# Low halves of the FFN weight slabs formed by an accumulating DMA in place of a GpSimd subtract

A Trainium2 kernel in raw Bass, reviewed for correctness before it was run.

## The reference

~~~python
import jax, jax.numpy as jnp
from jax import lax
import numpy as np
D_MODEL = 1024
BATCH = 1
SEQ = 512
DEPTH = 2
CHUNK = 64
REC_CHUNK = 16
Q_BLOCK = 128
N_MEM = 256
EPS = 1e-6
MASK_VALUE = -1e30
LB_FLOOR = 1e-30
MLA_HEADS = 4
MLA_Q_LORA = 256
MLA_KV_LORA = 256
MLA_NOPE = 128
MLA_ROPE = 64
MLA_V = 128
MLA_QK = MLA_NOPE + MLA_ROPE
ROPE_THETA = 10000.0
GLA_HEADS = 4
GLA_DK = 32
GLA_DV = 64
GLA_GATE_RANK = 16
GLA_TAU = 16.0
HGRN_HEADS = 4
HGRN_DK = 64
HGRN_DV = 64
D_MIX = MLA_HEADS * MLA_V + GLA_HEADS * GLA_DV + HGRN_HEADS * HGRN_DV
IN_SIZES = (
    MLA_Q_LORA, MLA_KV_LORA, MLA_ROPE,
    GLA_HEADS * GLA_DK, GLA_HEADS * GLA_DK, GLA_HEADS * GLA_DV,
    GLA_GATE_RANK, GLA_HEADS * GLA_DV,
    HGRN_HEADS * HGRN_DK, HGRN_HEADS * HGRN_DK,
    HGRN_HEADS * HGRN_DV, HGRN_HEADS * HGRN_DV,
)
P_IN = sum(IN_SIZES)
CA_HEADS = 4
CA_HEAD_DIM = 128
D_FF = 2816
CONV_WIDTH = 3
kernel_name = 'hybrid_mla_gla_hgrn2_memory_convglu'
def rms_norm(x, gain):
    xf = x.astype(jnp.float32)
    y = xf * lax.rsqrt(jnp.mean(xf * xf, axis=-1, keepdims=True) + EPS)
    return y.astype(x.dtype) * gain
def rotary(x, cos, sin):
    x1, x2 = jnp.split(x, 2, axis=-1)
    return jnp.concatenate([x1 * cos - x2 * sin, x2 * cos + x1 * sin], axis=-1)
def chunked_gated_recurrence(q, k, v, log_decay):
    B, S, H, DK = q.shape
    DV = v.shape[-1]
    n = S // REC_CHUNK
    def to_chunks(t):
        return t.astype(jnp.float32).reshape(B, n, REC_CHUNK, H, t.shape[-1]).transpose(0, 3, 1, 2, 4)
    qc, kc, vc, gc = to_chunks(q), to_chunks(k), to_chunks(v), to_chunks(log_decay)
    b = jnp.cumsum(gc, axis=3)
    b_last = b[:, :, :, -1:, :]
    causal = jnp.tril(jnp.ones((REC_CHUNK, REC_CHUNK), dtype=jnp.float32))
    rel = b[:, :, :, :, None, :] - b[:, :, :, None, :, :]
    pair_decay = jnp.exp(jnp.minimum(rel, 0.0)) * causal[:, :, None]
    scores = jnp.einsum('bhnid,bhnjd,bhnijd->bhnij', qc, kc, pair_decay)
    o_intra = jnp.einsum('bhnij,bhnjv->bhniv', scores, vc)
    updates = jnp.einsum('bhnjd,bhnjv->bhndv', kc * jnp.exp(b_last - b), vc)
    decays = jnp.exp(b_last[:, :, :, 0, :])
    def step(state, inp):
        decay, upd = inp
        return decay[..., None] * state + upd, state
    init = jnp.zeros((B, H, DK, DV), jnp.float32)
    _, starts = lax.scan(step, init, (jnp.moveaxis(decays, 2, 0), jnp.moveaxis(updates, 2, 0)))
    starts = jnp.moveaxis(starts, 0, 2)
    o_inter = jnp.einsum('bhnid,bhndv->bhniv', qc * jnp.exp(b), starts)
    o = (o_intra + o_inter).transpose(0, 2, 3, 1, 4).reshape(B, S, H, DV)
    return o.astype(v.dtype)
def mla_mixer(q_lat, kv_lat, k_rope, cos, sin, q_lat_norm, w_q_up, kv_lat_norm, w_kv_up, q_norm, k_norm):
    B, S, _ = q_lat.shape
    H = MLA_HEADS
    q = (rms_norm(q_lat, q_lat_norm) @ w_q_up).reshape(B, S, H, MLA_QK)
    kv = (rms_norm(kv_lat, kv_lat_norm) @ w_kv_up).reshape(B, S, H, MLA_NOPE + MLA_V)
    k_nope, v = kv[..., :MLA_NOPE], kv[..., MLA_NOPE:]
    k = jnp.concatenate([k_nope, jnp.broadcast_to(k_rope[:, :, None, :], (B, S, H, MLA_ROPE))], axis=-1)
    q = rms_norm(q, q_norm)
    k = rms_norm(k, k_norm)
    q = jnp.concatenate([q[..., :MLA_NOPE], rotary(q[..., MLA_NOPE:], cos, sin)], axis=-1)
    k = jnp.concatenate([k[..., :MLA_NOPE], rotary(k[..., MLA_NOPE:], cos, sin)], axis=-1)
    n_blocks = S // Q_BLOCK
    q_blocks = jnp.moveaxis(q.reshape(B, n_blocks, Q_BLOCK, H, MLA_QK), 1, 0)
    key_chunk = jnp.arange(S) // CHUNK
    scale = MLA_QK ** -0.5
    def attend(args):
        qb, blk = args
        s = jnp.einsum('bqhd,bkhd->bhqk', qb, k).astype(jnp.float32) * scale
        q_chunk = (blk * Q_BLOCK + jnp.arange(Q_BLOCK)) // CHUNK
        s = jnp.where(key_chunk[None, :] <= q_chunk[:, None], s, MASK_VALUE)
        p = jax.nn.softmax(s, axis=-1).astype(v.dtype)
        return jnp.einsum('bhqk,bkhd->bqhd', p, v)
    out = lax.map(attend, (q_blocks, jnp.arange(n_blocks)))
    return jnp.moveaxis(out, 0, 1).reshape(B, S, H * MLA_V)
def gla_mixer(q, k, v, gate_lr, r, w_gate, b_gate, out_norm):
    B, S, _ = q.shape
    H = GLA_HEADS
    log_alpha = jax.nn.log_sigmoid((gate_lr @ w_gate + b_gate).astype(jnp.float32)) / GLA_TAU
    o = chunked_gated_recurrence(
        q.reshape(B, S, H, GLA_DK) * (GLA_DK ** -0.5),
        k.reshape(B, S, H, GLA_DK),
        v.reshape(B, S, H, GLA_DV),
        log_alpha.reshape(B, S, H, GLA_DK))
    o = rms_norm(o, out_norm) * jax.nn.silu(r.reshape(B, S, H, GLA_DV))
    return o.reshape(B, S, H * GLA_DV)
def hgrn2_mixer(q, f_logit, i, g, lower_bound, out_norm):
    B, S, _ = q.shape
    H = HGRN_HEADS
    z = f_logit.astype(jnp.float32)
    log_f = jnp.logaddexp(jnp.log(jnp.maximum(lower_bound, LB_FLOOR)),
                          jnp.log1p(-lower_bound) + jax.nn.log_sigmoid(z))
    log_f = jnp.minimum(log_f, 0.0)
    one_minus_f = (1.0 - lower_bound) * jax.nn.sigmoid(-z)
    o = chunked_gated_recurrence(
        jax.nn.silu(q).reshape(B, S, H, HGRN_DK) * (HGRN_DK ** -0.5),
        one_minus_f.reshape(B, S, H, HGRN_DK),
        i.reshape(B, S, H, HGRN_DV),
        log_f.reshape(B, S, H, HGRN_DK))
    o = rms_norm(o, out_norm) * jax.nn.silu(g.reshape(B, S, H, HGRN_DV))
    return o.reshape(B, S, H * HGRN_DV)
def memory_cross_attention(h_norm, mem_norm, w_q, w_kv, q_norm, k_norm, w_out):
    B, S, _ = h_norm.shape
    M = mem_norm.shape[1]
    q = (h_norm @ w_q).reshape(B, S, CA_HEADS, CA_HEAD_DIM)
    kv = (mem_norm @ w_kv).reshape(B, M, CA_HEADS, 2 * CA_HEAD_DIM)
    k, v = kv[..., :CA_HEAD_DIM], kv[..., CA_HEAD_DIM:]
    q = rms_norm(q, q_norm)
    k = rms_norm(k, k_norm)
    s = jnp.einsum('bshd,bmhd->bhsm', q, k).astype(jnp.float32) * (CA_HEAD_DIM ** -0.5)
    p = jax.nn.softmax(s, axis=-1).astype(v.dtype)
    o = jnp.einsum('bhsm,bmhd->bshd', p, v).reshape(B, S, CA_HEADS * CA_HEAD_DIM)
    return o @ w_out
def conv_glu_ffn(h_norm, w_in, conv_w, conv_b, w_out):
    gate, up = jnp.split(h_norm @ w_in, 2, axis=-1)
    S = gate.shape[1]
    padded = jnp.pad(gate, ((0, 0), (CONV_WIDTH - 1, 0), (0, 0)))
    conv = conv_b
    for t in range(CONV_WIDTH):
        conv = conv + padded[:, t:t + S, :] * conv_w[t]
    return (jax.nn.silu(conv) * up) @ w_out
def setup_inputs(seed: int = 0) -> dict:
    key = jax.random.key(seed)
    ks = iter(jax.random.split(key, 40))
    f32 = jnp.float32
    out_scale = (2 * DEPTH) ** -0.5
    def dense(shape, fan_in, scale=1.0):
        return jax.random.normal(next(ks), shape, f32) * (scale * fan_in ** -0.5)
    def gain(shape):
        return 1.0 + 0.02 * jax.random.normal(next(ks), shape, f32)
    def small(shape):
        return 0.01 * jax.random.normal(next(ks), shape, f32)
    L = DEPTH
    x = jax.random.normal(next(ks), (BATCH, SEQ, D_MODEL), f32)
    mem = jax.random.normal(next(ks), (BATCH, N_MEM, D_MODEL), f32)
    start = jax.random.randint(next(ks), (BATCH, 1), 0, 4096, dtype=jnp.int32)
    positions = (start + jnp.arange(SEQ, dtype=jnp.int32)[None, :]).astype(jnp.int32)
    return {
        'x': x,
        'mem': mem,
        'positions': positions,
        'norm_mix': gain((L, D_MODEL)),
        'w_in': dense((L, D_MODEL, P_IN), D_MODEL),
        'mla_q_lat_norm': gain((L, MLA_Q_LORA)),
        'w_q_up': dense((L, MLA_Q_LORA, MLA_HEADS * MLA_QK), MLA_Q_LORA),
        'mla_kv_lat_norm': gain((L, MLA_KV_LORA)),
        'w_kv_up': dense((L, MLA_KV_LORA, MLA_HEADS * (MLA_NOPE + MLA_V)), MLA_KV_LORA),
        'mla_q_norm': gain((L, MLA_QK)),
        'mla_k_norm': gain((L, MLA_QK)),
        'gla_w_gate': dense((L, GLA_GATE_RANK, GLA_HEADS * GLA_DK), GLA_GATE_RANK),
        'gla_b_gate': small((L, GLA_HEADS * GLA_DK)),
        'gla_out_norm': gain((L, GLA_DV)),
        'hgrn_lb_logits': 0.1 * jax.random.normal(next(ks), (L, HGRN_HEADS * HGRN_DK), f32),
        'hgrn_out_norm': gain((L, HGRN_DV)),
        'w_mix_out': dense((L, D_MIX, D_MODEL), D_MIX, out_scale),
        'norm_ca': gain((L, D_MODEL)),
        'norm_mem': gain((L, D_MODEL)),
        'w_ca_q': dense((L, D_MODEL, CA_HEADS * CA_HEAD_DIM), D_MODEL),
        'w_ca_kv': dense((L, D_MODEL, 2 * CA_HEADS * CA_HEAD_DIM), D_MODEL),
        'ca_q_norm': gain((L, CA_HEAD_DIM)),
        'ca_k_norm': gain((L, CA_HEAD_DIM)),
        'w_ca_out': dense((L, CA_HEADS * CA_HEAD_DIM, D_MODEL), CA_HEADS * CA_HEAD_DIM, out_scale),
        'norm_ffn': gain((L, D_MODEL)),
        'w_ffn_in': dense((L, D_MODEL, 2 * D_FF), D_MODEL),
        'ffn_conv_w': dense((L, CONV_WIDTH, D_FF), CONV_WIDTH),
        'ffn_conv_b': small((L, D_FF)),
        'w_ffn_out': dense((L, D_FF, D_MODEL), D_FF, out_scale),
    }
def reference(x, mem, positions, norm_mix, w_in, mla_q_lat_norm, w_q_up, mla_kv_lat_norm, w_kv_up,
              mla_q_norm, mla_k_norm, gla_w_gate, gla_b_gate, gla_out_norm, hgrn_lb_logits, hgrn_out_norm,
              w_mix_out, norm_ca, norm_mem, w_ca_q, w_ca_kv, ca_q_norm, ca_k_norm, w_ca_out,
              norm_ffn, w_ffn_in, ffn_conv_w, ffn_conv_b, w_ffn_out):
    gamma = jax.nn.softmax(hgrn_lb_logits.astype(jnp.float32), axis=0)
    lower_bounds = jnp.cumsum(gamma, axis=0) - gamma[0]
    inv_freq = ROPE_THETA ** (-jnp.arange(0, MLA_ROPE, 2, dtype=jnp.float32) / MLA_ROPE)
    ang = positions.astype(jnp.float32)[..., None] * inv_freq
    cos = jnp.cos(ang)[:, :, None, :].astype(x.dtype)
    sin = jnp.sin(ang)[:, :, None, :].astype(x.dtype)
    split_points = np.cumsum(IN_SIZES)[:-1].tolist()
    h = x
    for l in range(DEPTH):
        n = rms_norm(h, norm_mix[l])
        (a_q_lat, a_kv_lat, a_k_rope, b_q, b_k, b_v, b_gate_lr, b_r,
         c_q, c_f, c_i, c_g) = jnp.split(n @ w_in[l], split_points, axis=-1)
        y_a = mla_mixer(a_q_lat, a_kv_lat, a_k_rope, cos, sin, mla_q_lat_norm[l], w_q_up[l],
                        mla_kv_lat_norm[l], w_kv_up[l], mla_q_norm[l], mla_k_norm[l])
        y_b = gla_mixer(b_q, b_k, b_v, b_gate_lr, b_r, gla_w_gate[l], gla_b_gate[l], gla_out_norm[l])
        y_c = hgrn2_mixer(c_q, c_f, c_i, c_g, lower_bounds[l], hgrn_out_norm[l])
        h = h + jnp.concatenate([y_a, y_b, y_c], axis=-1) @ w_mix_out[l]
        h = h + memory_cross_attention(rms_norm(h, norm_ca[l]), rms_norm(mem, norm_mem[l]),
                                       w_ca_q[l], w_ca_kv[l], ca_q_norm[l], ca_k_norm[l], w_ca_out[l])
        h = h + conv_glu_ffn(rms_norm(h, norm_ffn[l]), w_ffn_in[l], ffn_conv_w[l], ffn_conv_b[l], w_ffn_out[l])
    return h
_drawn_inputs = setup_inputs
def setup_inputs(seed=0):
    import zlib
    import numpy as np
    out = dict(_drawn_inputs(seed))
    spreads = {}
    factors = {'norm_mix': 5.178,
     'mla_q_lat_norm': 8.0,
     'mla_kv_lat_norm': 8.0,
     'mla_q_norm': 8.0,
     'mla_k_norm': 8.0,
     'gla_b_gate': 8.0,
     'gla_out_norm': 8.0,
     'hgrn_lb_logits': 8.0,
     'hgrn_out_norm': 8.0,
     'norm_ca': 8.0,
     'norm_mem': 8.0,
     'ca_q_norm': 8.0,
     'ca_k_norm': 8.0,
     'norm_ffn': 4.8,
     'ffn_conv_b': 8.0}
    for name, (base, spread) in spreads.items():
        noise = np.random.default_rng([zlib.crc32(name.encode()), seed]).standard_normal(out[name].shape)
        drawn = base * np.exp(spread * noise) if base else spread * noise
        out[name] = __import__('jax').numpy.asarray(drawn.astype(out[name].dtype))
    for name, factor in factors.items():
        out[name] = (out[name] * factor).astype(out[name].dtype)
    return out
~~~

## The kernel before

This version passed the check below.

Parts that the change does not touch are left out, as marked.

~~~python
def build_trunk(nc, A, out):
    import concourse.bass as bass
    from concourse import mybir
    from contextlib import ExitStack
    import math
    import numpy as np
    f32, f32r, bf16 = mybir.dt.float32, mybir.dt.float32r, mybir.dt.bfloat16
    i32, u8 = mybir.dt.int32, mybir.dt.uint8
    ACT, ALU, AX = mybir.ActivationFunctionType, mybir.AluOpType, mybir.AxisListType
    P = 128
    DEPTH, D, P_IN = A["w_in"].shape
    SEQ = A["x"].shape[1]
    NM = A["mem"].shape[1]
    NT, KD, MT = SEQ // P, D // P, NM // P
    QL, KVL = A["w_q_up"].shape[1], A["w_kv_up"].shape[1]
    NH = 4
    NOPE = VD = P
    QK = A["w_q_up"].shape[2] // NH
    ROPE = QK - NOPE
    GDK, GDV = A["gla_w_gate"].shape[2] // NH, A["gla_out_norm"].shape[1]
    RANK = A["gla_w_gate"].shape[1]
    HDK, HDV = A["hgrn_lb_logits"].shape[1] // NH, A["hgrn_out_norm"].shape[1]
    DFF = A["w_ffn_out"].shape[1]
    CONV = A["ffn_conv_w"].shape[1]
    FC = DFF // P
    FG = 2
    FCG = FC // FG
    EPS, MASKED, TAU, THETA, LB_FLOOR, BLOCK = 1e-6, -1e30, 16.0, 10000.0, 1e-30, 64
    C_QL, C_KVL = 0, QL
    C_ROPE = C_KVL + KVL
    C_BQ = C_ROPE + ROPE
    C_BK = C_BQ + NH * GDK
    C_BV = C_BK + NH * GDK
    C_LR = C_BV + NH * GDV
    C_BR = C_LR + RANK
    C_CQ = C_BR + NH * GDV
    C_CF = C_CQ + NH * HDK
    C_CI = C_CF + NH * HDK
    C_CG = C_CI + NH * HDV
    HALF = D // 2
    ROPE_LR = ROPE + RANK
    V_TOK = NH * GDV - (P - ROPE_LR)
# ... lines 43 to 48 left out
    ROWS = at
# ... lines 50 to 54 left out
    SPREAD = at
# ... lines 56 to 72 left out
    FEATS = [C_CF, C_CF + P, C_CQ, C_CQ + P, C_BQ, C_BK]
    slab(("feat", 0), KD, P, cut(A["w_in"], 0, KD, FEATS[0], P))
    PAIR = 2 * QK
# ... lines 76 to 96 left out
    TOK_COLS = {"bvr": V_TOK + NH * GDV, "cig": 2 * NH * GDV}
# ... lines 98 to 126 left out
        slab(("caq", n), 2, NH * P, cut(A["w_ca_q"], 2 * n, 2, 0, NH * P))
    memory_slabs(1)
    for half in range(2):
        half_of("cao", A["w_ca_out"], NH, half)
    for g in range(FG):
        for c in range(FCG):
            slab(("gate", g, c), KD, P, cut(A["w_ffn_in"], 0, KD, (g * FCG + c) * P, P))
            slab(("up", g, c), KD, P, cut(A["w_ffn_in"], 0, KD, DFF + (g * FCG + c) * P, P))
        for half in range(2):
            half_of(("ffo", g), A["w_ffn_out"], FCG, half, k0=g * FCG)
    NS = len(slabs)
    RAW, SPLIT, SLAB = 3, 3, 1024
    FIRST_K = KD // 2
    with ExitStack() as ctx:
        def sb(name, shape, dt=f32):
            return ctx.enter_context(nc.sbuf_tensor(name, shape, dt))
        h = sb("h", [P, KD, SEQ])
        raw = [sb(f"raw{i}", [P, SLAB]) for i in range(RAW)]
        w_hi = [sb(f"w_hi{i}", [P, SLAB], f32r) for i in range(SPLIT)]
        w_lo = [sb(f"w_lo{i}", [P, SLAB], f32r) for i in range(SPLIT)]
        ident = sb("ident", [P, P])
        ones = sb("ones", [P, P])
        pair_eye = sb("pair_eye", [P, P])
        LEVELS = (2, 4, 8, 16, 32, 64)
        BLOCKS = (1,) + LEVELS
# ... lines 152 to 164 left out
        KB = 1024
        ARENA = 157 * KB
# ... lines 167 to 204 left out
        Q, K = place("Q", R4, [P, 3, SEQ]), place("K", R4 + 6, [P, 3, SEQ])
# ... lines 206 to 230 left out
        junk_v = place("junk_v", R5 + 4, [P, NH, QK], bf16)
        lb_rows = place("lb_rows", R4 + 0, [DEPTH * 2, P])
        lb_t = place("lb_t", R4 + 1, [P, 8, 2, DEPTH])
        pos_i = place("pos_i", R4 + 2, [P, NT], i32)
        pos_f = place("pos_f", R4 + 3, [P, NT])
        ang = place("ang", R4 + 4, [P, NT, ROPE // 2])
        turns_i = place("turns_i", R4 + 5, [P, NT, ROPE // 2], i32)
        turns = place("turns", R4 + 6, [P, NT, ROPE // 2])
        over = place("over", R4 + 7, [P, NT, ROPE // 2])
        freq = place("freq", R4 + 8, [P, ROPE // 2])
        pairs = place("pairs", R4 + 9, [P, len(LEVELS), P // 2])
        pb = [ctx.enter_context(nc.psum_tensor(f"bank{i}", [P, 512], f32)) for i in range(8)]
        names = """lo_split hi_split slab_used spread_in mem_in rows_t gains_ready chain_v chain_a chain_p
            hT_mm h_in h_sq_done h_sq_sum r_cols_mm hk_mm hk_evac x_hi_done x_lo_done r_done r_diag_done r_mm r_bc_done
            lat_mm lat_evac lat_sq_done lat_sq_sum lat_hi_done lat_lo_done lat_ss_mm r_lat_done
            rope_mm rope_lr_done rope_t rope_evac q_mm q_evac k_mm k_evac v_mm v_evac qk_ss qk_r qk_done qkT_mm qkT_evac
            feat_mm feat_evac f_sig q_silu tok_mm tok_evac gate_mm gate_exp gate_min gate_done
            score_mm score_max score_exp probs_done probsT_mm probsT_evac pv_mm pv_hi pv_lo
            qk_prod pair_prod diag_mm diag_evac decays_done scores_base q_level k_level sweep_mm swept khat_t khat_evac u_mm state_done o_mm o_sq_done o_evac o_ss o_r o_done yT_mm yT_hi yT_lo
            proj_mm h_added mem_r memT_mm m_hi_done m_lo_done ckv_mm ckv_evac ck_ss ck_r ck_done ckT_mm ckT_evac
            cq_mm cq_evac cq_ss cq_r cqT_mm cqT_evac
            ffn_mm gate_ready sg_done sg_scaled cig_half silu_done act_ready a_hi_done a_lo_done lbT first_rest_in first_hi first_lo zeroed qx_done q_scaled
            nope_in sq_done tab_done kr_done identity_done constants_made bounds_done nope_done pos_in logits_in mix_rows_in rows_in pairs_made logits_shifted logits_exp angles_done tables_done""".split()
        S = {n: ctx.enter_context(nc.semaphore(n)) for n in names}
        raw_in = [ctx.enter_context(nc.semaphore(f"raw_in{i}")) for i in range(RAW)]
        x_in = [ctx.enter_context(nc.semaphore(f"x_in{t}")) for t in range(NT)]
        stored = ctx.enter_context(nc.semaphore("stored"))
        def gain_of(layer, name, n):
            c = rows_of[name][0] + n
            return gains_all[:, layer, c:c + 1]
        def spread_col(name):
            c, n = spread_of[name]
            return spread[:, c:c + n]
        def nope_of(tok, t):
            return tok[:, t, :].rearrange("p (r y) -> p r y", r=2)[:, :, 0:2 * NOPE].rearrange("p r (h x) -> p r h x", h=2)
        def rope_of(tok, t):
            return tok[:, t, :].rearrange("p (r y) -> p r y", r=2)[:, :, 2 * NOPE:PAIR].rearrange("p r (h x) -> p r h x", h=2)
        def chain(eng, sem):
# ... lines 269 to 274 left out
        MLA_GROUPS, CA_GROUPS = ((0, 1), (2,), (3,)), ((0, 1), (2, 3))
        MLA_ITEMS = NH * len(MLA_GROUPS)
        H_ADDS = 2 * NT
        ATT, R_MIX, R_CA, R_FFN, R_LAT, R_MEM = 0, 128, 140, 152, 164, 180
        R_CK, R_CQ = 186, 210
        R_QK, R_O, R_KR = 260, 420, 548
        DIAG = 516
        FLIGHT = 3
        def pv_after(base):
            return FLIGHT + (2 if base else 1)
        FOURS = (tuple(range(4)), tuple(range(4, 8)))
        PROJ_BANKS = ((FOURS[1], FOURS[0]), ((2, 3, 4, 5), (0, 1, 6, 7)), (FOURS[1], FOURS[0]), (FOURS[0], FOURS[1]))
        MLA_BANKS, CA_BANKS = ((0, 1), (2,), (3,)), ((4, 5, 3), (6, 7), (0, 1))
        CIG_UNITS = {1: 4, **{i: 1 for i in range(3, 15)}}
        EXPANDS = 9
        SWEEP_UNITS = (2, 1, 1, 1, 1, 2)
        MIX_UNITS = {"k_hat": 2, "o": 4, "y": 2}
        U_BANKS, O_BANKS = (3, 0, 1), (2, 3, 0, 1)
        def block_decay(m, rows_, f):
            n = SEQ // m
            if m <= 2:
                return (decay if m == 1 else decay_m)[rows_, f, 0:n]
            return decay_x[rows_, f, SEQ // 2 - 2 * n:SEQ // 2 - n]
        def odd_blocks(a, m):
            return a.rearrange("p f (b two m) -> p f b two m", two=2, m=m)[:, :, :, 1, :]
        PER_LAYER = dict(
            lo_split=NS, hi_split=NS, spread_in=16 * (1 + len(spread_of)), mem_in=16 * MT, zeroed=7, pair_prod=1, lat_sq_sum=2, tab_done=8,
            qk_prod=1, scores_base=2 * NT, decays_done=len(BLOCKS), k_level=2 * len(BLOCKS), h_sq_done=3 * KD, h_sq_sum=3, r_cols_mm=2, rope_mm=1, lat_mm=4,
            r_mm=2, feat_mm=len(FEATS), lat_ss_mm=1, rope_t=1, q_mm=2 * NT, k_mm=NT, v_mm=NT, tok_mm=2 * NT, qkT_mm=4 * NT,
            gate_mm=1, diag_mm=2, score_mm=20, probsT_mm=20, pv_mm=2 * NH, sweep_mm=4 * len(LEVELS), khat_t=3, u_mm=NT - 1,
            o_mm=NT, yT_mm=4, proj_mm=8 * NT, memT_mm=KD // 2, ckv_mm=2 * MT, cq_mm=NT, ckT_mm=2, cqT_mm=NT, ffn_mm=2 * FC,
            x_hi_done=3 * KD, cig_half=1, r_done=2, lat_sq_done=4, lat_hi_done=4, r_lat_done=1, rope_evac=1, q_evac=2 * NT, sq_done=2 * NT,
            k_evac=NT, v_evac=NT, qk_r=2 * NT, tok_evac=2 * NT, f_sig=1, q_silu=1, qkT_evac=4 * NT, gate_exp=1, gate_done=1,
            diag_evac=2, score_exp=20, probsT_evac=20, pv_hi=2 * NH, qx_done=2 * len(LEVELS), khat_evac=3, o_sq_done=NT, o_evac=NT, o_r=NT,
            yT_hi=4, sg_done=1, sg_scaled=NT, mem_r=1, m_hi_done=KD, ckv_evac=2 * MT, ck_r=1, cq_evac=NT, ckT_evac=2, cqT_evac=NT, cq_r=NT,
            silu_done=2 * FC, a_hi_done=FC, x_lo_done=3 * KD, r_bc_done=2, lat_evac=4, rope_lr_done=1,
            lat_lo_done=4, feat_evac=len(FEATS), qk_ss=2 * NT, qk_done=2 * NT, kr_done=1, q_scaled=1, gate_min=1, score_max=20,
            probs_done=20, q_level=2 * len(LEVELS) + 4, pv_lo=2 * NH, swept=4 * len(LEVELS), state_done=NT - 1, o_ss=NT,
            o_done=NT, yT_lo=4, h_added=8 * NT, m_lo_done=KD, ck_ss=1, ck_done=1, cq_ss=NT, gate_ready=FC, act_ready=FC,
# ... lines 314 to 316 left out
        with nc.Block() as block:
            arrivals, total = [], [0] * RAW
            @block.sync
            def _(sp):
                def x_tile(t):
                    sp.dma_start(x_tok[:, t, :], A["x"][0, t * P:(t + 1) * P, :]).then_inc(x_in[t], 16)
                def small_rows():
                    for name, (r0, n) in rows_of.items():
# ... lines 325 to 327 left out
                        src = src.rearrange("l t (c p) -> (t c) l p", p=P) if len(src.shape) == 3 else \
                            src.rearrange("l (c p) -> c l p", p=P)
                        sp.dma_start(rows[r0 - KD:r0 - KD + n, :, :], src).then_inc(S["rows_in"], 16)
                    for i, name in enumerate(("mla_q_norm", "mla_k_norm")):
                        sp.dma_start(nope_gains[:, i, :], A[name][:, 0:NOPE].rearrange("l p -> p l"),
# ... lines 333 to 335 left out
                for layer in range(DEPTH):
                    for i, (nk, cols, src) in enumerate(slabs):
                        gi = layer * NS + i
                        if i == slab_at["q_up", 0]:
                            sp.dma_start(w_gate[ROPE:ROPE_LR, :], A["gla_w_gate"][layer]).then_inc(S["spread_in"], 16)
                            for name, (c, n) in spread_of.items():
                                sp.dma_start(spread[:, c:c + n], A[name][layer].partition_broadcast(P)
                                             ).then_inc(S["spread_in"], 16)
                        if i == slab_at["mix", 1, 0]:
                            sp.wait_ge(S["pv_mm"], past(layer, "pv_mm") + NH)
                            sp.wait_ge(S["gate_done"], past(layer, "gate_done") + 1)
                            sp.wait_ge(S["probsT_mm"], past(layer, "probsT_mm") + MLA_ITEMS)
                            sp.wait_ge(S["sweep_mm"], past(layer, "sweep_mm") + 4 * len(LEVELS))
                            for m in range(MT):
                                sp.dma_start(mem_tok[:, m, :], A["mem"][0, m * P:(m + 1) * P, :]).then_inc(S["mem_in"], 16)
                        if gi >= RAW:
                            sp.wait_ge(S["lo_split"], gi - RAW + 1)
                        for dst, part in src(layer, raw[gi % RAW]):
                            if gi == 0:
                                sp.dma_start(dst[:, 0:FIRST_K, :], part[:, 0:FIRST_K, :]).then_inc(raw_in[0], 16)
                                x_tile(NT - 1)
                                sp.dma_start(dst[:, FIRST_K:KD, :], part[:, FIRST_K:KD, :]).then_inc(S["first_rest_in"], 16)
                            else:
                                sp.dma_start(dst, part).then_inc(raw_in[gi % RAW], 16)
                            total[gi % RAW] += 16
                        arrivals.append(total[gi % RAW])
                        if gi == 0:
                            small_rows()
                for half in range(2):
                    for t in range(NT):
                        sp.wait_ge(S["h_added"], DEPTH * PER_LAYER["h_added"] - NT * (2 - half) + t + 1)
                        c = slice(half * HALF, (half + 1) * HALF)
                        sp.dma_start(out[0, t * P:(t + 1) * P, c], h_tok[:, t, c]).then_inc(stored, 16)
                sp.wait_ge(stored, 16 * 2 * NT)
            def block_decays(pool, layer):
                pool.wait_ge(S["qkT_mm"], past(layer, "qkT_mm") + 4 * NT)
# ... lines 372 to 377 left out
            def pair_products(pool, layer):
# ... lines 379 to 381 left out
                even, odd = [a[:, :, :, 0] for a in pairs_of_], [a[:, :, :, 1] for a in pairs_of_]
                pool.tensor_tensor(even[0], odd[1], even[2], ALU.mult).then_inc(S["pair_prod"], 1)
                pool.wait_ge(S["pair_prod"], past(layer, "pair_prod") + 1)
                for f in (slice(0, 1), slice(1, 3)):
                    pool.tensor_tensor(even[2][:, f], even[2][:, f], odd[3][:, f], ALU.mult).then_inc(S["k_level"], 1)
# ... lines 387 to 393 left out
            def score_bases(pool, layer):
                pool.wait_ge(S["cig_half"], past(layer, "cig_half") + 1)
                for x in range(2):
                    pool.memset(Qx[x][0][:, :, :], 0.0).then_inc(S["zeroed"], 1)
                pool.wait_ge(S["diag_evac"], past(layer, "diag_evac") + 2)
                for x in range(2):
                    score_base(pool, x)
            def recurrences(pool, layer):
                pool.wait_ge(S["score_mm"], past(layer, "score_mm") + MLA_ITEMS)
                pool.memset(state[:, :, :], 0.0).then_inc(S["zeroed"], 1)
                pool.wait_ge(S["tok_mm"], past(layer, "tok_mm") + 2 * NT)
                for x in range(2):
                    pool.memset(Qx[x][1][:, :, :], 0.0).then_inc(S["zeroed"], 1)
                for li, m in enumerate(LEVELS):
                    for x, f in enumerate((slice(0, 1), slice(1, 3))):
# ... lines 409 to 420 left out
            def _(pool):
# ... lines 422 to 442 left out
                    link(pool.affine_select(out=level, in_=level, compare_op=ALU.is_ge, fill=0.0, base=0,
                                            pattern=[[-2 * m, c], [0, m]], channel_multiplier=1))
                    pool.affine_select(out=level, in_=level, compare_op=ALU.is_ge, fill=0.0, base=m - 1,
                                       pattern=[[2 * m, c], [0, m]], channel_multiplier=-1).then_inc(S["pairs_made"], 1)
                for layer in range(DEPTH):
                    for i, (nk, cols, _) in enumerate(slabs):
                        gi, n, c0 = layer * NS + i, nk * cols, 0
                        if gi == 0:
                            c0 = FIRST_K * P
                            pool.wait_ge(S["first_hi"], 1)
                            pool.tensor_tensor(w_lo[0][:, 0:c0], raw[0][:, 0:c0], w_hi[0][:, 0:c0].bitcast(f32), ALU.subtract
                                               ).then_inc(S["first_lo"], 1)
                        pool.wait_ge(S["hi_split"], gi + 1)
                        pool.tensor_tensor(w_lo[gi % SPLIT][:, c0:n], raw[gi % RAW][:, c0:n],
                                           w_hi[gi % SPLIT][:, c0:n].bitcast(f32), ALU.subtract).then_inc(S["lo_split"], 1)
                        if 2 <= gi < 2 + len(LEVELS):
                            pairs_of(gi - 2)
                        if i == SPLIT - 1:
                            for half in range(2):
                                pool.memset(qT_r[:, 2 * half:2 * half + 2, :], 0.0).then_inc(S["zeroed"], 1)
                        if i == slab_at["kv_up", 1]:
                            pool.wait_ge(S["spread_in"], past(layer, "spread_in") + 16 * (1 + len(spread_of)))
                            pool.wait_ge(S["tables_done"], 2)
                            for z, name in enumerate(("mla_q_norm", "mla_k_norm")):
                                g1, g2 = (spread_col(name)[:, x:x + ROPE // 2].unsqueeze(1).to_broadcast([P, NT, ROPE // 2])
                                          for x in (NOPE, NOPE + ROPE // 2))
                                for j, (g_, table) in enumerate(((g1, cos), (g2, sin), (g2, cos), (g1, sin))):
                                    pool.tensor_tensor(rot_tab[:, 4 * z + j], table[:, :, :], g_, ALU.mult
                                                       ).then_inc(S["tab_done"], 1)
                        if i == slab_at["feat", 0]:
                            pool.wait_ge(S["lat_sq_done"], past(layer, "lat_sq_done") + 4)
                            for n in range(2):
                                pool.tensor_tensor(lat_sq[:, 2 * n, :], lat_sq[:, 2 * n, :], lat_sq[:, 2 * n + 1, :], ALU.add
                                                   ).then_inc(S["lat_sq_sum"], 1)
                        if i == slab_at["cig", 0]:
                            pool.wait_ge(S["qkT_mm"], past(layer, "qkT_mm") + 4 * NT)
# ... lines 479 to 490 left out
            def _(pe):
                def turn_rows(src, n):
                    for l in range(DEPTH):
                        mm = pe.transpose(pb[6][:, l * P:l * P + n], src[0:n, l, :], ident[0:n, 0:n])
                    mm.then_inc(S["rows_t"], 1)
                pe.wait_ge(S["identity_done"], 1)
                pe.wait_ge(S["logits_in"], 16)
                pe.transpose(pb[7][:, 0:2 * DEPTH], lb_rows[:, :], ident[0:2 * DEPTH, 0:2 * DEPTH]).then_inc(S["lbT"], 1)
                freed[7] = (S["bounds_done"], 1)
                freed[6] = (S["gains_ready"], 1)
                for layer in range(DEPTH):
                    def mark(ins, sem):
                        ins.then_inc(sem, 1)
                        count[id(sem)] = count.get(id(sem), 0) + 1
                        return sem, count[id(sem)]
                    def claim(b):
                        if b in freed:
                            pe.wait_ge(*freed[b])
                    def use(name):
                        nk, cols, _ = slabs[slab_at[name]]
                        i = layer * NS + slab_at[name]
                        pe.wait_ge(S["lo_split"], i + 1)
                        return [w[i % SPLIT][:, 0:nk * cols].rearrange("p (k c) -> p k c", k=nk) for w in (w_hi, w_lo)]
                    def product(o, a, b, first, last, after=lambda p: None):
                        (ah, al), (bh, bl) = a, b
                        pe.matmul(o, ah, bh, start=first, stop=False)
                        after(0)
                        pe.matmul(o, ah, bl, start=False, stop=False)
                        after(1)
                        mm = pe.matmul(o, al, bh, start=False, stop=last)
                        after(2)
                        return mm
                    def turn_x(k, t, b):
                        if t == 0:
# ... lines 525 to 694 left out
                    X = (x_hi, x_lo)
                    feature_chunk(("feat", 0), 0, 0, S["feat_mm"], (S["feat_evac"], past(layer, "feat_evac") + 1))
                    claim(1)
                    pe.wait_ge(S["lat_sq_sum"], past(layer, "lat_sq_sum") + 2)
                    for n in range(2):
                        for t in range(NT):
# ... lines 701 to 710 left out
                    L = (lat_hi, lat_lo)
# ... lines 712 to 716 left out
                    for n in range(1, len(FEATS)):
                        feature_chunk(("feat", n), n % 4, 0, S["feat_mm"], (S["feat_evac"], past(layer, "feat_evac") + n + 1))
                        if n == 2:
                            claim(7)
                            pe.wait_ge(S["spread_in"], past(layer, "spread_in") + 16 * (1 + len(spread_of)))
                            mark(pe.matmul(pb[7][:, :], w_gate[ROPE:ROPE_LR, :], rope_lr[ROPE:ROPE_LR, :], start=True, stop=True), S["gate_mm"])
                            freed[7] = (S["gate_min"], past(layer, "gate_min") + 1)
# ... lines 724 to 757 left out
                    def diagonals(pair, p):
                        if p == 0:
                            claim(3)
                            if pair:
                                pe.wait_ge(S["pair_prod"], past(layer, "pair_prod") + 1)
                            else:
                                pe.wait_ge(S["qk_prod"], past(layer, "qk_prod") + 1)
# ... lines 765 to 781 left out
                    pe.wait_ge(S["v_evac"], past(layer, "v_evac") + NT)
                    pe.wait_ge(S["zeroed"], past(layer, "zeroed") + 2)
                    def mla_score(o, hd, t, n):
                        pe.matmul(o, qT_n[:, hd, t * P:(t + 1) * P], kT_n[:, hd, 0:n], start=True, stop=False)
# ... lines 786 to 877 left out
                    YA, YB = (ya_hi, ya_lo), (yb_hi, yb_lo)
                    token_group([("mix", 0, n) for n in range(2, 4)], FOURS[1], HALF, YB, 0, lambda k: (S["yT_lo"], past(layer, "yT_lo") + k + 1),
                                S["proj_mm"], (S["h_added"], past(layer, "h_added")), opened=True, turned=True)
                    def memory_turned():
                        pe.wait_ge(S["mem_in"], past(layer, "mem_in") + 16 * MT)
                        for c in range(KD // 2):
                            claim(4 + c)
# ... lines 885 to 957 left out
            def _(act_):
# ... lines 959 to 968 left out
                def gains_in(r0, r1, n):
                    act_.wait_ge(S["rows_t"], n)
                    act_.activation(gains_all[:, :, r0:r1], pb[6][:, 0:DEPTH * P].rearrange("p (l r) -> p l r", l=DEPTH)[:, :, 0:r1 - r0],
                                    ACT.Copy).then_inc(S["gains_ready"], 1)
                    act_.wait_ge(S["gains_ready"], n)
                gains_in(0, KD, 1)
                act_.wait_ge(S["constants_made"], 1)
                for layer in range(DEPTH):
                    def split_through(i):
                        while nsplit[0] <= min(i, DEPTH * NS - 1):
                            k = nsplit[0]
                            n = slabs[k % NS][0] * slabs[k % NS][1]
                            act_.wait_ge(raw_in[k % RAW], arrivals[k])
                            if k >= SPLIT:
                                act_.wait_ge(*released[k - SPLIT])
                            act_.activation(w_hi[k % SPLIT][:, 0:n], raw[k % RAW][:, 0:n], ACT.Copy).then_inc(S["hi_split"], 1)
                            nsplit[0] += 1
                    def ahead(name):
                        split_through(layer * NS + slab_at[name] + SPLIT - 1)
                    def inverse_rms(dst, tmp, ss, n, done):
                        link(act_.activation(tmp, ss, ACT.Ln, bias=eps_c[:, 0:1], scale=1.0 / n))
                        act_.activation(dst, tmp, ACT.Exp, scale=-0.5).then_inc(done, 1)
                    LOG_EXP = "natural_log_exp_and_others"
                    def norm(w, name, ks):
                        for k in ks:
                            act_.wait_ge(S["h_added"], past(layer, "h_added") + (w - 1 if w < 3 else 3) * H_ADDS + k + 1)
                            act_.activation(x_hi[:, k, :], h[:, k, :], ACT.Copy,
                                            scale=gain_of(layer + w // 3, name, k)).then_inc(S["x_hi_done"], 1)
                        for k in ks:
                            act_.activation(h_sq[:, k, :], h[:, k, :], ACT.Square).then_inc(S["h_sq_done"], 1)
# ... lines 999 to 1001 left out
                    def r_of_rows(n):
                        act_.wait_ge(S["r_mm"], past(layer, "r_mm") + n + 1)
                        inverse_rms(r_bc[:, :], r_bc[:, :], pb[4][:, :], D, S["r_bc_done"])
                    def attend(base, banks, groups, n_keys, scale, pT, pr, y, turns_first, between):
                        score_banks, turn_banks, pv_banks = banks
                        n_groups = len(groups)
# ... lines 1008 to 1051 left out
                    if layer == 0:
                        c = FIRST_K * P
                        act_.wait_ge(raw_in[0], 16)
                        act_.activation(w_hi[0][:, 0:c], raw[0][:, 0:c], ACT.Copy).then_inc(S["first_hi"], 1)
                        for k in range(KD):
                            act_.wait_ge(S["hT_mm"], k + 1)
                            act_.activation(x_hi[:, k, :], pb[k][:, :], ACT.Copy, scale=gain_of(0, "norm_mix", k)).then_inc(S["x_hi_done"], 1)
                            if k == 1:
                                act_.wait_ge(S["first_rest_in"], 16)
                                act_.activation(w_hi[0][:, c:], raw[0][:, c:], ACT.Copy).then_inc(S["hi_split"], 1)
                                nsplit[0] = 1
                            if k == KD - 3:
# ... lines 1064 to 1086 left out
                    for n in range(4):
# ... lines 1088 to 1090 left out
                        g_ = gain_of(layer, "mla_q_lat_norm", n) if n < 2 else gain_of(layer, "mla_kv_lat_norm", n - 2)
                        act_.activation(lat_hi[:, n, :], lat[:, n, :], ACT.Copy, scale=g_).then_inc(S["lat_hi_done"], 1)
                    ahead(("feat", 0))
                    act_.wait_ge(S["lat_ss_mm"], past(layer, "lat_ss_mm") + 1)
# ... lines 1095 to 1100 left out
                    for n in range(2):
                        ahead(("q_up", n))
                        for t in range(NT):
                            act_.wait_ge(S["q_mm"], past(layer, "q_mm") + NT * n + t + 1)
                            act_.activation(q_tok[:, t, n * 2 * QK:(n + 1) * 2 * QK], pb[4 * n + t][:, 0:2 * QK], ACT.Copy,
                                            scale=small[:, R_LAT + 8 + t:R_LAT + 9 + t]).then_inc(S["q_evac"], 1)
                    act_.wait_ge(S["lat_ss_mm"], past(layer, "lat_ss_mm") + 1)
                    for t in range(NT):
# ... lines 1109 to 1111 left out
                    for t in range(NT):
                        act_.wait_ge(S["k_mm"], past(layer, "k_mm") + t + 1)
                        act_.activation(nope_of(k_tok, t), pb[t][:, :].rearrange("p (r h x) -> p r h x", r=2, h=2), ACT.Copy,
                                        scale=small[:, R_LAT + 12 + t:R_LAT + 13 + t]).then_inc(S["k_evac"], 1)
                    ahead(("kv_up", 1))
                    for t in range(NT):
                        act_.wait_ge(S["v_mm"], past(layer, "v_mm") + t + 1)
                        act_.activation(v_tok[:, t, :], pb[4 + t][:, :], ACT.Copy,
                                        scale=small[:, R_LAT + 12 + t:R_LAT + 13 + t]).then_inc(S["v_evac"], 1)
                    for t in range(NT):
                        act_.wait_ge(S["k_evac"], past(layer, "k_evac") + t + 1)
# ... lines 1123 to 1127 left out
                    for t in range(NT):
                        c = R_QK + 4 * t
                        act_.wait_ge(S["qk_ss"], past(layer, "qk_ss") + t + 1)
                        link(act_.activation(small[:, c + 96:c + 100], small[:, c + 64:c + 68], ACT.Ln, bias=eps_c[:, 2:3]))
                        act_.activation(small[:, c + 128:c + 132], small[:, c + 96:c + 100], ACT.Exp, scale=-0.5).then_inc(S["qk_r"], 1)
                    for t in range(NT):
                        ahead(("feat", t + 2))
# ... lines 1135 to 1143 left out
                    act_.wait_ge(S["gate_min"], past(layer, "gate_min") + 1)
                    act_.activation(decay[:, 0, :], decay[:, 0, :], ACT.Exp, scale=1.0 / TAU).then_inc(S["gate_done"], 1)
                    def qkT(z, ts):
                        dn, dr = ((qT_n, qT_r), (kT_n, kT_r))[z]
                        for t in ts:
                            b = 2 * (t % 2)
                            act_.wait_ge(S["qkT_mm"], past(layer, "qkT_mm") + 2 * (z * NT + t) + 1)
                            act_.activation(dn[:, :, t * P:(t + 1) * P], pb[b][:, :].rearrange("p (h q) -> p h q", h=NH),
                                            ACT.Copy, scale=gain_of(layer, "mla_qk_nope", 0) if z else 1.0).then_inc(S["qkT_evac"], 1)
                            act_.wait_ge(S["qkT_mm"], past(layer, "qkT_mm") + 2 * (z * NT + t) + 2)
                            two = pb[b + 1][:, 0:2 * P].rearrange("p (r q) -> p r q", r=2)
# ... lines 1155 to 1174 left out
                    for t in range(NT):
                        act_.wait_ge(S["tok_mm"], past(layer, "tok_mm") + t + 1)
                        act_.activation(bv_tok[:, t, 0:V_TOK], pb[4 + t][:, 0:V_TOK], ACT.Copy, scale=r_mix(t))
                        act_.activation(sg_tok[:, t, 0:256], pb[4 + t][:, V_TOK:V_TOK + 256], ACT.Silu, scale=r_mix(t)).then_inc(S["tok_evac"], 1)
                    act_.preload_act_table_set(LOG_EXP)
                    ahead(("cig", 0))
                    def attention_between(i):
# ... lines 1182 to 1192 left out
                        if i == EXPANDS:
                            act_.wait_ge(S["zeroed"], past(layer, "zeroed") + 4)
                            act_.wait_ge(S["q_level"], past(layer, "q_level") + 4)
                        if EXPANDS <= i < EXPANDS + NH:
# ... lines 1197 to 1201 left out
                    def recurrent_values(ts):
                        for t in ts:
                            act_.wait_ge(S["tok_mm"], past(layer, "tok_mm") + NT + t + 1)
                            act_.activation(ci_tok[:, t, :], pb[4 + t][:, 0:256], ACT.Copy, scale=r_mix(t))
                            act_.activation(sg_tok[:, t, 256:512], pb[4 + t][:, 256:512], ACT.Copy, scale=r_mix(t)).then_inc(S["tok_evac"], 1)
                    recurrent_values((0, 1))
                    for li, m in enumerate(LEVELS):
                        for x in range(2):
                            if li + 1 < len(LEVELS):
                                act_.wait_ge(S["q_level"], past(layer, "q_level") + 4 + 2 * li + x + 1)
                                if li == 0:
                                    act_.wait_ge(S["zeroed"], past(layer, "zeroed") + 6 + x)
                                else:
                                    act_.wait_ge(S["sweep_mm"], past(layer, "sweep_mm") + 4 * (li - 1) + 2 * (x + 1))
# ... lines 1216 to 1238 left out
                    for c in range(4):
                        act_.wait_ge(S["yT_mm"], past(layer, "yT_mm") + c + 1)
                        act_.activation(yb_hi[:, c, :], pb[c][:, :], ACT.Copy).then_inc(S["yT_hi"], 1)
                    act_.wait_ge(S["mem_in"], past(layer, "mem_in") + 16 * MT)
                    ahead(("mix", 1, 1))
                    for m in range(MT):
# ... lines 1245 to 1249 left out
                    for k in range(KD):
                        act_.wait_ge(S["memT_mm"], past(layer, "memT_mm") + k // 2 + 1)
                        act_.activation(m_hi[:, k, :], pb[4 + k // 2][:, (k % 2) * NM:(k % 2 + 1) * NM], ACT.Copy,
                                        scale=gain_of(layer, "norm_mem", k)).then_inc(S["m_hi_done"], 1)
                    act_.wait_ge(S["mem_r"], past(layer, "mem_r") + 1)
                    ahead(("ckv", 0, 3))
                    norm(1, "norm_ca", range(KD // 2, KD))
                    def memory_half(half):
                        for m in range(MT):
                            act_.wait_ge(S["ckv_mm"], past(layer, "ckv_mm") + MT * half + m + 1)
                            act_.activation(ckv_tok[:, m, half * HALF:(half + 1) * HALF], pb[4 - 4 * half + m][:, :], ACT.Copy,
                                            scale=small[:, R_MEM + 4 + m:R_MEM + 5 + m]).then_inc(S["ckv_evac"], 1)
                    ahead(("caq", 0))
                    memory_half(0)
# ... lines 1264 to 1269 left out
                    for t in range(NT):
                        act_.wait_ge(S["cq_mm"], past(layer, "cq_mm") + t + 1)
                        act_.activation(cq_tok[:, t, :], pb[t][:, :], ACT.Copy,
                                        scale=small[:, R_CA + 8 + t:R_CA + 9 + t]).then_inc(S["cq_evac"], 1)
                    ahead(("ckv", 1, 0))
                    for r in range(2):
                        act_.wait_ge(S["ckT_mm"], past(layer, "ckT_mm") + r + 1)
                        act_.activation(ckT[:, 2 * r:2 * r + 2, :], pb[2 + r][:, :].rearrange("p (h q) -> p h q", h=2), ACT.Copy,
                                        scale=gain_of(layer, "ca_k_norm", 0)).then_inc(S["ckT_evac"], 1)
                    ahead(("ckv", 1, 1))
                    for t in range(NT):
                        act_.wait_ge(S["cqT_mm"], past(layer, "cqT_mm") + t + 1)
                        act_.activation(cqT[:, :, t * P:(t + 1) * P], pb[4 + t][:, :].rearrange("p (h q) -> p h q", h=NH),
                                        ACT.Copy, scale=gain_of(layer, "ca_q_norm", 0)).then_inc(S["cqT_evac"], 1)
                    for t in range(NT):
                        c = R_CQ + 4 * t
# ... lines 1286 to 1705 left out
_INS = ['x', 'mem', 'positions', 'norm_mix', 'w_in', 'mla_q_lat_norm', 'w_q_up', 'mla_kv_lat_norm', 'w_kv_up',
# ... lines 1707 to 1709 left out
def kernel(**inputs):
# ... lines 1711 to 1716 left out
    for name in _INS:
        a = np.ascontiguousarray(inputs[name])
        arrays[f"in_{name}"] = a
        aps[name] = nc.dram_tensor(f"in_{name}", a.shape, mybir.dt.from_np(a.dtype), kind="ExternalInput").ap()
    out = nc.dram_tensor("out_h", inputs['x'].shape, mybir.dt.float32, kind="ExternalOutput").ap()
# ... lines 1722 to 1725 left out
~~~

## The change

Each weight slab is split into a float32r high half and a float32r remainder so that three matmuls recover near-fp32 precision. For the FFN slabs the change takes the remainder off GpSimd's arithmetic: ScalarE writes the negated rounded slab into `w_lo`, and a GpSimd-queue DMA adds the raw slab to it, leaving raw minus high. Per-slot semaphores `lo_in` report that DMA, and `low_ready(gi)` gives SP and PE the right semaphore and value for either kind of slab. Earlier slabs keep the GpSimd subtract, counted by `pool_lows`.

~~~diff
--- before.py
+++ after.py
@@ -135,8 +135,15 @@
         for half in range(2):
             half_of(("ffo", g), A["w_ffn_out"], FCG, half, k0=g * FCG)
     NS = len(slabs)
     RAW, SPLIT, SLAB = 3, 3, 1024
+    FIRST_DMA_LOW = slab_at["gate", 0, 0]
+    pool_lows, dma_lows = {}, {}
+    for gi in range(DEPTH * NS):
+        if gi % NS >= FIRST_DMA_LOW:
+            dma_lows[gi] = 16 * (sum(j % SPLIT == gi % SPLIT for j in dma_lows) + 1)
+        else:
+            pool_lows[gi] = len(pool_lows) + 1
     FIRST_K = KD // 2
     with ExitStack() as ctx:
         def sb(name, shape, dt=f32):
             return ctx.enter_context(nc.sbuf_tensor(name, shape, dt))
@@ -239,9 +246,9 @@
         over = place("over", R4 + 7, [P, NT, ROPE // 2])
         freq = place("freq", R4 + 8, [P, ROPE // 2])
         pairs = place("pairs", R4 + 9, [P, len(LEVELS), P // 2])
         pb = [ctx.enter_context(nc.psum_tensor(f"bank{i}", [P, 512], f32)) for i in range(8)]
-        names = """lo_split hi_split slab_used spread_in mem_in rows_t gains_ready chain_v chain_a chain_p
+        names = """lo_split hi_split negated slab_used spread_in mem_in rows_t gains_ready chain_v chain_a chain_p
             hT_mm h_in h_sq_done h_sq_sum r_cols_mm hk_mm hk_evac x_hi_done x_lo_done r_done r_diag_done r_mm r_bc_done
             lat_mm lat_evac lat_sq_done lat_sq_sum lat_hi_done lat_lo_done lat_ss_mm r_lat_done
             rope_mm rope_lr_done rope_t rope_evac q_mm q_evac k_mm k_evac v_mm v_evac qk_ss qk_r qk_done qkT_mm qkT_evac
             feat_mm feat_evac f_sig q_silu tok_mm tok_evac gate_mm gate_exp gate_min gate_done
@@ -252,8 +259,11 @@
             ffn_mm gate_ready sg_done sg_scaled cig_half silu_done act_ready a_hi_done a_lo_done lbT first_rest_in first_hi first_lo zeroed qx_done q_scaled
             nope_in sq_done tab_done kr_done identity_done constants_made bounds_done nope_done pos_in logits_in mix_rows_in rows_in pairs_made logits_shifted logits_exp angles_done tables_done""".split()
         S = {n: ctx.enter_context(nc.semaphore(n)) for n in names}
         raw_in = [ctx.enter_context(nc.semaphore(f"raw_in{i}")) for i in range(RAW)]
+        lo_in = [ctx.enter_context(nc.semaphore(f"lo_in{i}")) for i in range(SPLIT)]
+        def low_ready(gi):
+            return (lo_in[gi % SPLIT], dma_lows[gi]) if gi in dma_lows else (S["lo_split"], pool_lows[gi])
         x_in = [ctx.enter_context(nc.semaphore(f"x_in{t}")) for t in range(NT)]
         stored = ctx.enter_context(nc.semaphore("stored"))
         def gain_of(layer, name, n):
             c = rows_of[name][0] + n
@@ -297,9 +307,9 @@
             return decay_x[rows_, f, SEQ // 2 - 2 * n:SEQ // 2 - n]
         def odd_blocks(a, m):
             return a.rearrange("p f (b two m) -> p f b two m", two=2, m=m)[:, :, :, 1, :]
         PER_LAYER = dict(
-            lo_split=NS, hi_split=NS, spread_in=16 * (1 + len(spread_of)), mem_in=16 * MT, zeroed=7, pair_prod=1, lat_sq_sum=2, tab_done=8,
+            spread_in=16 * (1 + len(spread_of)), mem_in=16 * MT, zeroed=7, pair_prod=1, lat_sq_sum=2, tab_done=8,
             qk_prod=1, scores_base=2 * NT, decays_done=len(BLOCKS), k_level=2 * len(BLOCKS), h_sq_done=3 * KD, h_sq_sum=3, r_cols_mm=2, rope_mm=1, lat_mm=4,
             r_mm=2, feat_mm=len(FEATS), lat_ss_mm=1, rope_t=1, q_mm=2 * NT, k_mm=NT, v_mm=NT, tok_mm=2 * NT, qkT_mm=4 * NT,
             gate_mm=1, diag_mm=2, score_mm=20, probsT_mm=20, pv_mm=2 * NH, sweep_mm=4 * len(LEVELS), khat_t=3, u_mm=NT - 1,
             o_mm=NT, yT_mm=4, proj_mm=8 * NT, memT_mm=KD // 2, ckv_mm=2 * MT, cq_mm=NT, ckT_mm=2, cqT_mm=NT, ffn_mm=2 * FC,
@@ -348,9 +358,9 @@
                             sp.wait_ge(S["sweep_mm"], past(layer, "sweep_mm") + 4 * len(LEVELS))
                             for m in range(MT):
                                 sp.dma_start(mem_tok[:, m, :], A["mem"][0, m * P:(m + 1) * P, :]).then_inc(S["mem_in"], 16)
                         if gi >= RAW:
-                            sp.wait_ge(S["lo_split"], gi - RAW + 1)
+                            sp.wait_ge(*low_ready(gi - RAW))
                         for dst, part in src(layer, raw[gi % RAW]):
                             if gi == 0:
                                 sp.dma_start(dst[:, 0:FIRST_K, :], part[:, 0:FIRST_K, :]).then_inc(raw_in[0], 16)
                                 x_tile(NT - 1)
@@ -451,8 +461,12 @@
                             c0 = FIRST_K * P
                             pool.wait_ge(S["first_hi"], 1)
                             pool.tensor_tensor(w_lo[0][:, 0:c0], raw[0][:, 0:c0], w_hi[0][:, 0:c0].bitcast(f32), ALU.subtract
                                                ).then_inc(S["first_lo"], 1)
+                        if gi in dma_lows:
+                            pool.wait_ge(S["negated"], sum(j <= gi for j in dma_lows))
+                            pool.dma_start(w_lo[gi % SPLIT][:, 0:n], raw[gi % RAW][:, 0:n], accum_op=ALU.add).then_inc(lo_in[gi % SPLIT], 16)
+                            continue
                         pool.wait_ge(S["hi_split"], gi + 1)
                         pool.tensor_tensor(w_lo[gi % SPLIT][:, c0:n], raw[gi % RAW][:, c0:n],
                                            w_hi[gi % SPLIT][:, c0:n].bitcast(f32), ALU.subtract).then_inc(S["lo_split"], 1)
                         if 2 <= gi < 2 + len(LEVELS):
@@ -508,9 +522,11 @@
                             pe.wait_ge(*freed[b])
                     def use(name):
                         nk, cols, _ = slabs[slab_at[name]]
                         i = layer * NS + slab_at[name]
-                        pe.wait_ge(S["lo_split"], i + 1)
+                        pe.wait_ge(*low_ready(i))
+                        if i in dma_lows:
+                            pe.wait_ge(S["hi_split"], i + 1)
                         return [w[i % SPLIT][:, 0:nk * cols].rearrange("p (k c) -> p k c", k=nk) for w in (w_hi, w_lo)]
                     def product(o, a, b, first, last, after=lambda p: None):
                         (ah, al), (bh, bl) = a, b
                         pe.matmul(o, ah, bh, start=first, stop=False)
@@ -980,8 +996,10 @@
                             n = slabs[k % NS][0] * slabs[k % NS][1]
                             act_.wait_ge(raw_in[k % RAW], arrivals[k])
                             if k >= SPLIT:
                                 act_.wait_ge(*released[k - SPLIT])
+                            if k in dma_lows:
+                                act_.activation(w_lo[k % SPLIT][:, 0:n], raw[k % RAW][:, 0:n], ACT.Copy, scale=-1.0).then_inc(S["negated"], 1)
                             act_.activation(w_hi[k % SPLIT][:, 0:n], raw[k % RAW][:, 0:n], ACT.Copy).then_inc(S["hi_split"], 1)
                             nsplit[0] += 1
                     def ahead(name):
                         split_through(layer * NS + slab_at[name] + SPLIT - 1)
~~~

## The check

The check is the build for the chip, then a run in the instruction-level simulator with its race detector on. The run must end, and the outputs must be finite and agree with the reference within bounds. The ways it can end:

A. it passes
B. a data race: two accesses to the same memory (SBUF, PSUM or DRAM) that nothing orders, a PSUM bank conflict among them
C. a semaphore race: a wait that different increments can meet, or an increment or clear that is not ordered with a wait and can change what the wait sees
D. deadlock or hang: instructions wait on each other for ever, whether the build finds the cycle, the simulator stops, or the run times out
E. NaN or inf turns up in an output or on the way
F. wrong values: finite, but they differ from the reference by more than the check allows
G. a read of memory that was never written or still holds another tile's data, or an access out of bounds
H. the build refuses the kernel: no space, an operand or instruction that the hardware rules do not allow, or a check of the builder such as low-precision accumulation
I. the chip stops the program with an error

## The review, before the run

**`raw` reuse (least trusted).** For a DMA slab j, ScalarE reads `raw[j % RAW]` twice. It first writes `w_lo` with `scale=-1.0` and increments `negated`. It then writes `w_hi` and increments `hi_split`. The accumulating DMA reads `raw` as a third reader.

SP refills the slot at gi = j + 3 after only `sp.wait_ge(*low_ready(gi - RAW))`, which for j is `lo_in[j % 3]`. The chain behind that value is negate(j), then `negated`, then `pool.wait_ge(S["negated"], ...)`, then the DMA, then `lo_in`. The second activation is not in it.

In the old code the same SP wait did cover the `w_hi` read, because GpSimd waited `hi_split >= gi + 1` before its subtract. The new branch runs `continue` before that wait. The author saw the lost implication on PE and added `pe.wait_ge(S["hi_split"], i + 1)`, but SP got no counterpart.

Take j = `FIRST_DMA_LOW`. SP may write `raw[j % 3]` once `lo_in[j % 3]` reaches 16, while `hi_split` may still be j. `negated` for j proves only that ScalarE finished slab j-1 and the negate of j. SP's other FFN-phase waits carry nothing later.

Timing hides this. The high copy of 1024 elements takes about 1.04 µs and starts right after the negate, while the DMA has a fixed cost of about 2 µs besides its data movement. Values would probably be right, but no semaphore orders the read and the write, which is what a race detector reports. The hole recurs on every FFN slab whose slot is refilled, including the last three of layer 0 against the first three loads of layer 1.

**Build risk.** The new transfer is the visible code's only GpSimd-queue DMA. The Trainium skill's SBUF page says about 208 KiB per partition remain after the 16 KiB descriptor scratch for such DMAs. Visible tensors already take 157 (arena) + 16 (`h`) + 36 (`raw`, `w_hi`, `w_lo`) + 1.5 = 210.5 KiB. The hidden constructor has therefore probably shrunk the scratch, and the change does not restore it. The DMA also combines accumulate with an fp32 to float32r cast. The Trainium skill's DMA page allows each on GpSimd but does not say that the pair is accepted.

**`w_lo` and `w_hi` slots.** ScalarE waits `released[k - SPLIT]` before either write. PE releases a slot only after using both halves. The DMA follows the negate through `negated`. Safe.

**`lo_in` counts.** `dma_lows` gives 16, 32, ... per slot across both layers. DMA gi+3 needs negate(gi+3), which needs PE's release of gi, which follows PE's wait on gi. SP's wait on gi precedes the load that lets ScalarE negate gi+3. Two DMAs never share a semaphore in flight. Safe.

**`negated`, `lo_split`, `hi_split`.** `negated` has one increment per DMA slab, against a running count. `pool_lows` counts only subtracts, so layer 1 continues correctly past the FFN gap. ScalarE still raises `hi_split` once per slab, so `gi + 1` stays right. Visible waits on the two keys dropped from `PER_LAYER` use global counts.

**Deadlock.** Load, negate, DMA, PE and release follow the old direction. The `continue` skips the later `if i ==` actions, and the visible ones all belong to slabs before the FFN. Hidden lines could hold an FFN action, which is a small risk.

**Numerics.** Rounding is symmetric, so `w_lo` starts at minus the high half, and adding `raw` gives the old remainder. The accumulator is always written first, over the same `0:n`.

**DMA reads.** `raw` has landed before the DMA, because ScalarE waits `raw_in` before the negate. PE waits the full 16 before reading `w_lo`.

Chances: A 9%, B 62%, C 2%, D 3%, E 1%, F 3%, G 1%, H 17%, I 2%.

Forecast: B

## The result

The version failed with a data race.

~~~text
RaceCondition: Single-core race (core 0)
WRITE(raw2) without proper synchronization with prior op READ(raw2) which is Activation instruction #371, but this WRITE is only synchronized with Activation instructions through #370. The current op is SDMA packets on HWDGE queue of SP (qSPDynamicHW) engines 0,1,2,3,4,5,6,7,8,9,10,11,12,13,14,15 (#96 on engine 0).
Prior Instruction I-10624 : ACT Activation out=[dt.float32r@w_hi2_set:[[1024, 128], [1, 1024]]] in=[dt.float32@raw2_set:[[1024, 128], [1, 1024]], 0, 1, 0] func=ActivationFunctionType.Copy  update:S[hi_split]++1
Current Instruction I-291 :  SP DMACopy wait:S[lo_in2]>=16 out=[dt.float32@raw2_set:[[1024, 128], [128, 8], [1, 128]]] in=[dt.float32@in_w_ffn_in_set+2944:[[5632, 128], [720896, 8], [1, 128]]] queue=qSPDynamicHW mode=Copy oob_is_err=True cce_op=AluOpType.bypass single_packet=False ant_dge_precooked=True  update:S[raw_in2]+=16
~~~

## The repair

A later version passed the same check. Against the failing version:

~~~diff
--- before.py
+++ after.py
@@ -354,18 +354,20 @@
                         if i == slab_at["mix", 1, 0]:
                             sp.wait_ge(S["pv_mm"], past(layer, "pv_mm") + NH)
                             sp.wait_ge(S["gate_done"], past(layer, "gate_done") + 1)
                             sp.wait_ge(S["probsT_mm"], past(layer, "probsT_mm") + MLA_ITEMS)
                             sp.wait_ge(S["sweep_mm"], past(layer, "sweep_mm") + 4 * len(LEVELS))
                             for m in range(MT):
                                 sp.dma_start(mem_tok[:, m, :], A["mem"][0, m * P:(m + 1) * P, :]).then_inc(S["mem_in"], 16)
                         if gi >= RAW:
                             sp.wait_ge(*low_ready(gi - RAW))
+                            if gi - RAW in dma_lows:
+                                sp.wait_ge(S["hi_split"], gi - RAW + 1)
                         for dst, part in src(layer, raw[gi % RAW]):
                             if gi == 0:
                                 sp.dma_start(dst[:, 0:FIRST_K, :], part[:, 0:FIRST_K, :]).then_inc(raw_in[0], 16)
                                 x_tile(NT - 1)
                                 sp.dma_start(dst[:, FIRST_K:KD, :], part[:, FIRST_K:KD, :]).then_inc(S["first_rest_in"], 16)
                             else:
                                 sp.dma_start(dst, part).then_inc(raw_in[gi % RAW], 16)
                             total[gi % RAW] += 16
                         arrivals.append(total[gi % RAW])
~~~

## Why

**The fault.** In the changed version three instructions read a DMA slab's raw slot. ScalarE reads it twice, in this order:

- the negate, `act_.activation(w_lo[k % SPLIT][:, 0:n], raw[k % RAW][:, 0:n], ACT.Copy, scale=-1.0).then_inc(S["negated"], 1)`;
- the high copy into `w_hi`, which increments `hi_split`.

The accumulating DMA on the GpSimd queue is the third reader. The new branch's only wait before it is `pool.wait_ge(S["negated"], sum(j <= gi for j in dma_lows))`.

SP reloads the slot after `sp.wait_ge(*low_ready(gi - RAW))`. For a DMA slab that is `lo_in`. Going back from `lo_in` gives the DMA, then `negated`, then the negate. The high copy comes after the negate on ScalarE and signals only `hi_split`, which SP does not wait for.

Before the change, SP's `sp.wait_ge(S["lo_split"], gi - RAW + 1)` covered the high copy by implication. GpSimd had waited on `pool.wait_ge(S["hi_split"], gi + 1)` before its subtract. The new branch leaves by `continue` before that line, so the implication is gone. PE received its own `pe.wait_ge(S["hi_split"], i + 1)`, but SP's wait for this reload is on `lo_in`, which does not depend on that PE wait, so that line cannot help here.

**The tool's message.** The reload reads `in_w_ffn_in` at offset 2944 with row step 5632.

- 5632 is 2 × 2816, the width of `w_ffn_in`. 2944 is 2816 + 128, the column of slab `("up", 0, 1)` in layer 0.
- The FFN slabs run gate 0, up 0, gate 1, up 1. This one is therefore `FIRST_DMA_LOW + 3`, and the slab it overwrites is `FIRST_DMA_LOW`.
- That slab is the first DMA slab of its slot, so `dma_lows` gives 16, which matches `wait:S[lo_in2]>=16`.

The prior read writes `w_hi2` and updates `hi_split`, so it is the high copy, activation #371. The reload is ordered only through #370. The negate stands directly before the high copy in the code, so #370 fits it.

**The repair.** It adds `if gi - RAW in dma_lows:` and `sp.wait_ge(S["hi_split"], gi - RAW + 1)`. ScalarE raises `hi_split` once per slab in order, so that value means the high copy of slab `gi - RAW` has completed. This is a cure: the wait stands on the very read the tool named. The existing `lo_in` wait still covers the DMA's read and, through it, the negate. The test uses the global index, so it also covers the last three slabs of layer 0 against the first three loads of layer 1. It adds no cycle, because no wait stands between the negate and the high copy. Every line the repair adds serves this fault.

Making the high copy precede the negate would place it ahead of the instruction that raises `negated`. That form is not run, so whether it suffices is not shown.

**What is not settled.** The run stopped at one reload, so the same hole on later FFN slabs follows from the code alone. Whether the simulated values would have been wrong is not shown. The repaired version passed, so the `lo_in` counts, the accumulating DMA into float32r and the numerics held in that version's simulated check.

## On a chip

The missing order is real on a chip: if the reload landed before the high copy had read the slot, `w_hi` would hold part of the slab loaded next into that slot and the products would be wrong. By the Trainium skill's pages "ScalarE: Activation LUTs" and "DMA: Bandwidth & Descriptors", the copy of 1024 elements takes about 1 µs and a GpSimd-queue DMA has a fixed cost of about 2 µs besides its data movement, so timing would probably hide it. No chip run is shown.

## The review in hindsight

The review was right, and it named the place, the buffer and the first slab affected. The deciding step was to walk back from SP's wait through `lo_in`, the DMA and `negated`, and to find that "The second activation is not in it." Comparing this with the old path, where GpSimd's `hi_split` wait carried the guarantee past SP, showed what the `continue` removed. It also noticed that PE had been given a replacement wait and SP had not.

The build risk, held at 17%, did not come about: the simulator ran, so the builder accepted the memory layout and the accumulating DMA into float32r. The inference that the scratch had been shrunk rested on the visible 210.5 KiB against about 208 KiB; the constructor itself is among the lines left out.

## What to carry to other kernels

When a producer of a completion signal is replaced, list what the old signal implied through the waits ahead of it, and check each waiter for every item lost. Here one `lo_split` wait had stood for both the subtract and the high copy, while its successor stood for the negate and the DMA but not for the high copy. Before a buffer is refilled, list all its readers and trace each to the refill's waits. An instruction issued after the one that signals is not covered by that signal, even on the same engine.
